# A change to a kernel

A Trainium2 kernel in Tile. Each change is traced through the code before it is run; then its result is given, and at the end why.

## The inputs

From the reference program:

~~~python
D_MODEL = 1024
BATCH = 1
SEQ = 512
DEPTH = 2
GRID_W = 64
CTX_LEN = 256
HEAD_DIM = 64
MIX_W = D_MODEL
Q_BLOCK = 128
ROPE_THETA = 10000.0
DIFF_HEADS = MIX_W // 2 // (2 * HEAD_DIM)
DIFF_QK = DIFF_HEADS * 2 * HEAD_DIM
DIFF_V = DIFF_HEADS * 2 * HEAD_DIM
GQA_HEADS = MIX_W // 2 // HEAD_DIM
GQA_KV_HEADS = max(1, GQA_HEADS // 4)
GQA_GROUP = GQA_HEADS // GQA_KV_HEADS
GQA_Q = GQA_HEADS * HEAD_DIM
GQA_KV_W = GQA_KV_HEADS * HEAD_DIM
AB_Q = DIFF_QK + GQA_Q
AB_KV = DIFF_QK + DIFF_V + 2 * GQA_KV_W
AB_OUT = DIFF_V + GQA_Q
WINDOW = 128
WIN_HEADS = MIX_W // 2 // HEAD_DIM
WIN_KV_HEADS = max(1, WIN_HEADS // 4)
WIN_GROUP = WIN_HEADS // WIN_KV_HEADS
WIN_Q = WIN_HEADS * HEAD_DIM
WIN_KV_W = WIN_KV_HEADS * HEAD_DIM
NA_HEADS = MIX_W // 2 // HEAD_DIM
NA_W = NA_HEADS * HEAD_DIM
NA_ROWS_MAX = 8
NA_COLS = 16
CD_Q = WIN_Q + NA_W
CD_KV = 2 * WIN_KV_W + 2 * NA_W
CD_OUT = WIN_Q + NA_W
N_GROUPS = 4
EXPERTS_PER_GROUP = 8
TOP_K_IN_GROUP = 2
MOE_BLOCK = 128
def setup_inputs(seed=0):
    out = dict(first_inputs(seed))
    for name, value in second_inputs(seed + 1).items():
        if name != "x":
            out[name + "_2"] = value
    return out
def setup_inputs(seed=0):
    import zlib
    import numpy as np
    out = dict(_drawn_inputs(seed))
    spreads = {}
    factors = {'mod_b': 3.254,
     'diff_lambda': 5.607,
     'diff_subln_g': 8.0,
     'gqa_qk_g': 24.886,
     'win_sink': 59.336,
     'na_rpb': 64.0,
     'moe_b_group': 28.322,
     'moe_b_router': 21.578,
     'b_alpha_2': 2.874,
     'gla_norm_g_2': 6.053,
     'b_gate_2': 8.0,
     'post_mix_g_2': 3.43,
     'pre_ffn_g_2': 3.343,
     'post_ffn_g_2': 50.572,
     'ff_conv_b_2': 4.932}
    for name, (base, spread) in spreads.items():
        noise = np.random.default_rng([zlib.crc32(name.encode()), seed]).standard_normal(out[name].shape)
        drawn = base * np.exp(spread * noise) if base else spread * noise
        out[name] = jnp.asarray(drawn.astype(out[name].dtype))
    for name, factor in factors.items():
        out[name] = (out[name] * factor).astype(out[name].dtype)
    return out
~~~

## The kernel

This version passes the check below. Parts that the changes do not touch are left out, as marked.

~~~python
import math
from contextlib import ExitStack
from itertools import chain
import numpy as np
import concourse.bass as bass
import concourse.tile as tile
from concourse import mybir
from concourse.bass import ds
from concourse.masks import make_identity
from concourse._compat import with_exitstack
F32 = mybir.dt.float32
FR = mybir.dt.float32r
BF = mybir.dt.bfloat16
I32 = mybir.dt.int32
AF = mybir.ActivationFunctionType
OP = mybir.AluOpType
# ... lines 17 to 19 left out
P = 128
D = 1024
KC = D // P
NLAT, NCTX = 512, 256
# ... lines 24 to 26 left out
LAM_INIT = 0.8 - 0.6 * math.exp(-0.3 * 0)
class Stream:
# ... lines 29 to 35 stand in the diff
        i = (len(self.raw) - self.skip) % n if n else 0
        new = [pool.tile([P, self.size], F32, name=f"raw{n + j}", bufs=1) for j in range(raws)]
        self.slots, self.skip = new + self.slots[i:] + self.slots[:i], len(self.raw)
# ... lines 39 to 79 stand in the diff
        y = front(i + 1) if i + 1 < n else None
        yield
        back(i, x)
        x = y
class Parts:
    def __init__(self, pool, other):
        self.pool, self.other = pool, other
    def tile(self, shape, dtype, tag, name, **kw):
        pool, tag = self.other.get(tag, (self.pool, tag))
        return pool.tile(shape, dtype, tag=tag, name=name, **kw)
class Kern:
    def __init__(self, ctx, tc, A, dbg):
        self.ctx, self.tc, self.nc, self.A, self.dbg = ctx, tc, tc.nc, A, dbg
    def run(self):
# ... lines 94 to 103 left out
        for layer, nb in ((0, 6), (1, 4)):
            with tc.tile_pool(name=f"a{layer}", bufs=1) as atp:
# ... lines 106 to 110 left out
                ring = xs.enter_context(tc.tile_pool(name=f"ex{layer}", bufs=1, side="right"))
                rt = self.route_tables(ring)
                st = Stream(self, ring, self.expert_plan(layer, rt), 4, 3)
# ... lines 114 to 117 left out
            with tc.tile_pool(name=f"er{layer}", bufs=1) as more:
# ... lines 119 to 125 left out
    def mm3(self, out, lh, ll, rh, rl, start, stop):
        nc = self.nc
# ... lines 128 to 136 stand in the diff
        t = pool.tile([P, n], F32, tag="rs_t", name="rs_t")[:parts]
        m = pool.tile([P, n], F32, tag="rs_m", name="rs_m")[:parts]
        i = pool.tile([P, n], I32, tag="rs_i", name="rs_i")[:parts]
        nc.vector.tensor_scalar(i, v.bitcast(I32), 1, None, op0=OP.logical_shift_right)
        nc.vector.tensor_scalar(y.bitcast(I32), i, -1.0, float(0x5F3759DF), op0=OP.mult, op1=OP.add)
        nc.vector.tensor_scalar_mul(m, v, -0.5)
        for _ in range(3):
# ... lines 144 to 150 left out
    def consts(self):
        nc, tc, ctx, A = self.nc, self.tc, self.ctx, self.A
        cp = ctx.enter_context(tc.tile_pool(name="cp", bufs=1))
# ... lines 154 to 156 left out
    def first_consts(self):
        nc, tc, A = self.nc, self.tc, self.A
        self.cp = cp = self.res_stack.enter_context(tc.tile_pool(name="c1", bufs=1, side="right"))
        self.tri = cp.tile([P, P], BF, name="tri")
        with tc.tile_pool(name="c1t", bufs=1) as tp:
# ... lines 162 to 166 left out
        self.iota_r = cp.tile([P, P], F32, name="iota_r")
        nc.gpsimd.iota(self.iota_r, pattern=[[1, P]], base=0, channel_multiplier=0, allow_small_or_imprecise_dtypes=True)
# ... lines 169 to 173 left out
        self.small = self.res_stack.enter_context(tc.tile_pool(name="small", bufs=2, side="right"))
        self.mcol = cp.tile([P, 2, 2, KC, 2], F32, name="mcol")
    def silu_c(self, ps, pool):
        nc, A, cp = self.nc, self.A, self.cp
# ... lines 178 to 182 left out
        pt = ps.tile([P, 512], F32, tag="aux", name="pt")
        self.transpose(pt[:, :16], sr)
        self.c2 = cp.tile([P, KC, 2, 2], FR, name="c2")
        c2 = pt[:, :16].rearrange("p (w k) -> p k w", w=2)
# ... lines 187 to 201 stand in the diff
            yield
        return pm
    def first_mods(self, st, pool, ps):
        nc, A = self.nc, self.A
        pc = ps.tile([P, KC, 8], F32, tag="aux", name="pc")
        for j in (1, 0):
            row = pool.tile([5, D], F32, tag="row", name="row")
            nc.gpsimd.dma_start(row[4:5], A["mod_b"][0:1, j * D:(j + 1) * D])
            pm = yield from self.mod_products(st, ps)
            for n in range(2):
                nc.scalar.activation(row[:4, n * 512:(n + 1) * 512], pm[n], AF.Copy)
            for k in range(KC):
                self.transpose(pc[:, k, :5], row[:, k * P:(k + 1) * P])
            t = pool.tile([P, KC, 5], F32, tag="cols", name="cols")
            nc.scalar.activation(t, pc[:, :, :5], AF.Copy)
# ... lines 217 to 223 stand in the diff
        def fetch(out, ap):
# ... lines 225 to 231 stand in the diff
                g, b = small("mg"), small("mbb")
# ... lines 233 to 248 stand in the diff
                nc.vector.tensor_scalar_mul(t, t, 1.0 / ALPHA)
# ... lines 250 to 260 left out
                    pc = ps.tile([P, 2, 2, KC], F32, tag="aux", name="pc")
# ... lines 262 to 264 left out
    def normed(self, pool, x, out, eps):
        nc = self.nc
        st = pool.tile([P, 2, 6], F32, tag="ln_st", name="ln_st")
# ... lines 268 to 281 left out
            t = ps.tile([P, 4, P], F32, tag="aux", name="pt")
# ... lines 283 to 312 left out
            t = ps.tile([P, 3, P], F32, tag="aux", name="t")
# ... lines 314 to 317 left out
    def project(self, st, W, b, aT, pm, c0=0):
        for k in range(KC):
            if len(W) <= k // 2:
                W.append(st.get(ahead=st.bufs - 4))
            h, l = W[k // 2]
            tok = slice(b * P, (b + 1) * P)
# ... lines 324 to 330 stand in the diff
    def put_k(self, dh, dl, c):
        self.nc.scalar.activation(dh, c, AF.Copy)
        self.nc.vector.tensor_sub(dl, c, dh)
    def rope_to(self, dst, t, src, cs):
        nc = self.nc
        c, s = cs[:, 0], cs[:, 1]
# ... lines 337 to 340 left out
    def mixer_ab(self, atp):
        nc, tc, A, cp = self.nc, self.tc, self.A, self.cp
        NT, NB = NLAT + NCTX, 6
        with ExitStack() as es:
# ... lines 345 to 348 left out
            mp = ent(tc.tile_pool(name="m0m", bufs=1))
            tbl = ent(tc.tile_pool(name="m0t", bufs=1))
            qp = ent(tc.tile_pool(name="m0q", bufs=2))
            xl = op_.tile([P, 6, NT], F32, tag="oT", name="xl").rearrange("p a t -> p (a t)")
            xc = qp.tile([P, 6, NT], F32, tag="QK", name="xc").rearrange("p a t -> p (a t)")
            x = [(xl if b < 4 else xc)[:, b % 4 * D:(b % 4 + 1) * D] for b in range(NB)]
            xs = ExitStack()
# ... lines 356 to 369 stand in the diff
                    nc.sync.dma_start(x[b], A["x"][0, b * P:(b + 1) * P] if b < 4 else A["ctx"][0, (b - 4) * P:(b - 3) * P])
            xs.close()
            wp = ent(tc.tile_pool(name="m0w", bufs=1))
            st = Stream(self, wp, plan, 4, 6, 768)
            nlam = cp.tile([P, 1], F32, name="nlam")
            with tc.tile_pool(name="m0l", bufs=1) as lp:
# ... lines 376 to 396 left out
                rt = tbl.tile([P, 4, 2, 2, 64], F32, tag="rt", name="rt")
# ... lines 398 to 414 left out
                        t = ps.tile([P, 3, P], F32, tag="aux", name="t")
# ... lines 416 to 422 left out
            def project(u):
# ... lines 424 to 430 left out
                Q = QK[:, 0:nq]
# ... lines 432 to 440 left out
                    pm = ps.tile([P, 512], F32, tag="mm", name="pm")
# ... lines 442 to 498 left out
                    po = ps.tile([P, 512], F32, tag="aux", name="po")
# ... lines 500 to 511 left out
                        t = ps.tile([P, 3, P], F32, tag="aux", name="t")
# ... lines 513 to 525 left out
            def attend_gqa(u):
# ... lines 527 to 536 left out
                def back(i, p):
# ... lines 538 to 540 left out
                    po = ps.tile([P, 512], F32, tag="aux", name="po")
# ... lines 542 to 544 left out
                    rows, ch, tok = slice(o0, o0 + 64), 4 + (u - 4) * 2 + h // 2, slice(b * P, (b + 1) * P)
# ... lines 546 to 552 left out
                for i in range(4 * NB):
# ... lines 554 to 557 left out
                    if u == 5 and i % 4 == 0:
                        self.split(o[0][:, i // 4], o[1][:, i // 4], oT[:, i // 4])
            o = []
            first = project(0)
            for b in range(NB):
# ... lines 563 to 580 stand in the diff
        NT, NB = NLAT + NCTX, 6
        W = 80
        with ExitStack() as es:
            ent = es.enter_context
            op_ = ent(tc.tile_pool(name="m1o", bufs=1))
# ... lines 586 to 601 stand in the diff
            qp = ent(tc.tile_pool(name="m1q", bufs=2))
            t = op_.tile([P, 7 * NLAT], F32, tag="oT", name="t_o")
            ys, at = [t[:, i * D:(i + 1) * D] for i in range(2)], [t[:, i * 512:(i + 1) * 512] for i in (4, 5, 6)]
            t = qp.tile([P, 3584], F32, tag="QK", name="t_qk")
            gate, gain = [t[:, i * D:(i + 1) * D] for i in range(2)], t[:, 2 * D:3 * D]
            bias = qp.tile([P, D], F32, tag="VW", name="bias", bufs=1)
# ... lines 608 to 621 left out
            zero = ap.tile([P, 512], F32, tag="rp", name="zero", bufs=1)[:8]
# ... lines 623 to 633 left out
                        t = ps.tile([P, 3, P], F32, tag="aux", name="t")
# ... lines 635 to 657 left out
                    t = ps.tile([P, 3, P], F32, tag="aux", name="t")
# ... lines 659 to 661 left out
                po = ps.tile([P, 512], F32, tag="aux", name="po")
# ... lines 663 to 678 left out
                    pm = ps.tile([P, 512], F32, tag="mm", name="pm")
# ... lines 680 to 697 left out
            def attend_window(g):
                Q, K, V = ready[g]
                def front(i):
                    b, h = divmod(i, 4)
                    l0, l1 = max(0, b - 1), min(4, b + 2)
                    s0 = 512 - (l1 - l0) * P
                    q = Q[:, h, b * P:(b + 1) * P]
                    s = ps.tile([P, 768], F32, tag="s", name="s")
                    for w in range(2):
                        nc.tensor.matmul(s[:, s0:512], q, K[:, w, l0 * P:l1 * P], start=w == 0, stop=w == 1)
                    for w in range(2):
                        nc.tensor.matmul(s[:, 512:768], q, K[:, w, NLAT:NT], start=w == 0, stop=w == 1)
                    if b > 0:
                        nc.vector.tensor_add(s[:, s0:s0 + P], s[:, s0:s0 + P], wmask[:, 0])
                    if b < 3:
                        nc.vector.tensor_add(s[:, 512 - P:512], s[:, 512 - P:512], wmask[:, 1])
                    return softmax(s, s0, 768, 4 * g + h)
                def back(i, p):
                    b, h = divmod(i, 4)
                    o0 = (h % 2) * 64
                    po = values(p, [V[:, j] for j in [*range(max(0, b - 1), min(4, b + 2)), 4, 5]], o0)
                    nc.scalar.activation(oT[o0:o0 + 64, g * 2 + h // 2, b * P:(b + 1) * P], po, AF.Copy)
                yield from piped(16, front, back)
# ... lines 721 to 725 left out
                KX = qp.tile([P, 2, 2, NCTX], FR, tag="KX", name="KX")
                VX = qp.tile([P, 2, P], F32, tag="V", name="VX")
                VW = qp.tile([P, 4, 2, P], F32, tag="VW", name="VW", bufs=1)
                rp = ap.tile([P, 2, 256], F32, tag="rp", name="rp", bufs=1)
# ... lines 730 to 746 left out
                    pm = ps.tile([P, 512], F32, tag="mm", name="pm")
# ... lines 748 to 770 left out
            def attend_near(u):
                Q, K, KX, VX, VW, rp = ready[2 + u]
                nc.sync.dma_start(rp, A["na_rpb"][:, 2 * u:2 * u + 2])
                bms = {}
                def front(i):
                    g, h = divmod(i, 2)
                    if h == 0:
                        bms[g] = ap.tile([P, 2, 256], F32, tag="bm", name="bm", bufs=1)
                        nc.gpsimd.tensor_add(bms[g], rp, nmask[:, g:g + 1].to_broadcast([P, 2, 256]))
                    q = Q[:, h, g].rearrange("p r i -> p (r i)")
                    s = ps.tile([P, 768], F32, tag="s", name="s")
                    for w in range(2):
                        nc.tensor.matmul(s[:, 0:256], q, K[:, h, w, :, 16 * g:16 * g + 32], start=w == 0, stop=w == 1)
                    for w in range(2):
                        nc.tensor.matmul(s[:, 256:512], q, KX[:, h, w], start=w == 0, stop=w == 1)
                    nc.vector.tensor_add(s[:, 0:256], s[:, 0:256], bms[g][:, h])
                    return softmax(s, 0, 512, None)
                def back(i, p):
                    g, h = divmod(i, 2)
                    hs = slice(h * 64, (h + 1) * 64)
                    po = values(p, [VW[:, g, 0, hs], VW[:, g, 1, hs], VX[:, 0, hs], VX[:, 1, hs]], h * 64)
                    to = lambda t: t[hs, 4 + u, :NLAT].rearrange("p (r g i) -> p g r i", g=4, i=16)[:, g]
                    po = po.rearrange("p (r i) -> p r i", i=16)
                    if u < 3:
                        nc.scalar.activation(to(oT), po, AF.Copy)
                    else:
                        self.split(to(o[0]), to(o[1]), po)
                        if i < 7:
                            self.split(o[0][:, i, :NLAT], o[1][:, i, :NLAT], oT[:, i])
# ... lines 800 to 806 stand in the diff
                n = self.res[:, b]
                self.modulate(n, b, 1, aT, at, ps)
                if b < 4:
# ... lines 810 to 844 stand in the diff
        with ExitStack() as es:
# ... lines 846 to 863 left out
            with tc.tile_pool(name="txl", bufs=2) as lp:
# ... lines 865 to 877 left out
                def back(b, f):
                    fs = [lp.tile([P, KC, P], FR, tag="f" + x, name="f" + x, bufs=1) for x in "hl"]
                    for k0 in (0, 4):
                        t = ps.tile([P, 4, P], F32, tag="aux", name="t")
# ... lines 882 to 884 left out
                    pl = ps.tile([P, 512], F32, tag="aux", name="pl")
# ... lines 886 to 891 left out
                for n in range(2):
                    W = [st.get(), st.get()]
# ... lines 894 to 923 left out
    def tables(self, nb, lg, F, rt, rp, ps):
# ... lines 925 to 970 left out
        both = rp.tile([P, nb, 32], BF, name="both")
# ... lines 972 to 975 left out
        pp = ps.tile([P, 512], F32, tag="aux", name="pp")
# ... lines 977 to 981 left out
        pc = ps.tile([P, 512], F32, tag="aux", name="pc")
# ... lines 983 to 1007 left out
        nc.vector.tensor_copy(rt["reg"][:, 0], base[0:1])
        nc.vector.tensor_copy(rt["reg"][:, 1], pc[0:1, :32])
        rank = rt["rank"]
        for k in range(2):
            nc.vector.tensor_mul(t, oh[:, k], ppv)
            red(rank[:, k, :nb], t, OP.add)
        bt = rp.tile([P, 2, nb, 32], F32, name="bt")
        for k, w in enumerate((w1, w2)):
            nc.vector.tensor_mul(bt[:, k], oh[:, k], bc(w, 32))
# ... lines 1017 to 1027 stand in the diff
        tile_ = lambda name, *sh: rp.tile(list(sh), F32, name=name)
        t = tile_("okt", P, nb, 32)
        for k in range(2):
            nc.vector.tensor_mul(t, oh[:, k], self.iota_r[:, None, 0:32].to_broadcast([P, nb, 32]))
            e = tile_(f"oke{k}", P, nb)
            nc.vector.tensor_reduce(e, t, axis=AX.X, op=OP.add)
            nc.vector.scalar_tensor_tensor(rt["key"][:, k, :nb], e, 1024.0, rt["rank"][:, k, :nb], op0=OP.mult, op1=OP.add)
            nc.vector.tensor_copy(rt["val"][:, k, :nb, 0], self.tok1[:, :nb])
            nc.vector.tensor_scalar_add(rt["val"][:, k, :nb, 1], pos[:, k], 1.0)
            nc.vector.tensor_copy(rt["val"][:, k, :nb, 2], ws[k])
        p = ps.tile([P, 512], F32, tag="aux", name="po")
# ... lines 1039 to 1044 left out
        n = tile_("on", 32, 1)
# ... lines 1046 to 1048 left out
        p = ps.tile([P, 512], F32, tag="aux", name="po")
        nc.tensor.matmul(p[:32, 0:1], self.tri[:32, :32], nbf, start=True, stop=True)
        first = tile_("ofirst", 32, 1)
        nc.vector.tensor_copy(first, p[:32, 0:1])
        last = tile_("olast", 32, 1)
# ... lines 1054 to 1062 left out
        p = ps.tile([P, 512], F32, tag="aux", name="po")
        pv = p[:, :3 * (nj + 1)].rearrange("p (a j) -> p a j", a=3)
        nc.tensor.matmul(p[:, :3 * (nj + 1)], self.ones_b[:32], r.rearrange("p a j -> p (a j)"), start=True, stop=True)
        nc.vector.tensor_scalar(rt["je"][0:1, :nj], pv[0:1, 0, :nj], 31.0, None, op0=OP.min)
        nc.vector.tensor_copy(rt["je"][0:1, 15:16], pv[0:1, 2, 0:1])
        t = tile_("oj", P, nj)
        nc.vector.tensor_sub(t, self.iota_r[:, 0:nj], pv[:, 1, :nj])
        nc.vector.tensor_scalar(t, t, 1.0, 128.0, op0=OP.add, op1=OP.mult)
# ... lines 1071 to 1088 stand in the diff
        nc, tc, A = self.nc, self.tc, self.A
        nt = nb * P
        with ExitStack() as es:
            ent = es.enter_context
            ps = ent(tc.tile_pool(name="exps", bufs=2, space=PSUM))
            xg1 = ent(tc.tile_pool(name="exg", bufs=1))
            xp = ent(tc.tile_pool(name="exx", bufs=2))
            xg = [xg1.tile([P, D], F32, name=f"xg{i}") for i in range(3)]
# ... lines 1097 to 1104 left out
            def rows(e, move):
                with tc.issue_after(st.last):
                    start, n = (nc.values_load(rt["reg"][0:1, i, e:e + 1], engines=[mybir.EngineType.SP],
                                               min_val=0, max_val=2 * nt) for i in range(2))
                    done = []
# ... lines 1110 to 1120 left out
            def gather(x, gi):
                nc.gpsimd.indirect_dma_start(out=x, out_offset=None, in_=self.f_d[:nt],
                                             in_offset=bass.IndirectOffsetOnAxis(ap=gi, axis=0),
                                             bounds_check=nt - 1, oob_is_err=False)
            def turn(x):
                xs = [xp.tile([P, KC, P], FR, tag="x" + v, name="x" + v) for v in "hl"]
                for i in (0, 4):
                    t = ps.tile([P, 4, P], F32, tag="t", name="t")
                    for j in range(4):
                        self.transpose(t[:, j], x[:, (i + j) * P:(i + j + 1) * P])
                    self.split(xs[0][:, i:i + 4], xs[1][:, i:i + 4], t)
                return xs
            def up(xs, W):
                pms = []
                for i in range(2):
                    pm = ps.tile([P, 512], F32, tag=f"u{i}", name="pm")
                    for k in range(KC):
                        if k % 4 == 0:
                            w = W()
                        self.mm3(pm, xs[0][:, k], xs[1][:, k], w[0][:, k % 4], w[1][:, k % 4], k == 0, k == KC - 1)
                    pms.append(pm)
                sg = xp.tile([P, 512], F32, tag="sg", name="sg")
                nc.scalar.activation(sg, pms[0], AF.Silu)
                nc.vector.tensor_mul(sg, sg, pms[1])
                return sg
            def turn_up(sg):
                t = ps.tile([P, 4, P], F32, tag="t", name="t")
                for j in range(4):
                    self.transpose(t[:, j], sg[:, j * P:(j + 1) * P])
                gs = [xp.tile([P, 4, P], FR, tag="g" + v, name="g" + v) for v in "hl"]
                self.split(*gs, t)
                return gs
            def down(gs, W, sw):
                ys = xp.tile([P, D], F32, tag="ys", name="ys")
                pms = [ps.tile([P, 512], F32, tag="y", name="py") for _ in range(2)]
                for k in range(4):
                    if k % 2 == 0:
                        w = W()
                    for n in range(2):
                        c = slice(n * 512, (n + 1) * 512)
                        self.mm3(pms[n], gs[0][:, k], gs[1][:, k], w[0][:, k % 2, c], w[1][:, k % 2, c], k == 0, k == 3)
                for n in range(2):
                    c = slice(n * 512, (n + 1) * 512)
                    nc.scalar.activation(ys[:, c], pms[n], AF.Copy, scale=sw)
                    if layer == 1:
                        nc.gpsimd.tensor_mul(ys[:, c], ys[:, c], gate[:, c])
                return ys
# ... lines 1168 to 1180 stand in the diff
                    if gs:
                        ys = down(gs, get, rt["sw"][:, e - 1:e])
                    if e < 32:
                        gs_ = turn_up(sg)
# ... lines 1185 to 1187 left out
                    if e in range(4, 4 + 2 * nb, 2):
                        r = self.res[:, e // 2 - 2]
                        nc.gpsimd.tensor_mul(r, r, gb[:, 0])
# ... lines 1191 to 1224 stand in the diff
                        extra(js[-1] + 1)
            extra(0)
    def products(self, layer, out, b, k, add):
        kw = {"compute_op": OP.add} if add else {}
        self.nc.gpsimd.indirect_dma_start(out=out, out_offset=None, in_=self.y_d[:2 * (NLAT if layer else NLAT + NCTX)],
                                          in_offset=bass.IndirectOffsetOnAxis(ap=self.pos[:, k, b:b + 1], axis=0), **kw)
    def combine(self, layer, b, y=None, gate=None):
# ... lines 1232 to 1252 left out
    def turned(self, n, b, hT, pt):
        for k0 in (0, 4):
# ... lines 1255 to 1258 left out
            self.split(hT[0][:, k0:k0 + 4, tok], hT[1][:, k0:k0 + 4, tok], t)
    def second(self):
        nc, tc, A = self.nc, self.tc, self.A
        w_in = A["w_in_2"][0]
        plan = []
# ... lines 1264 to 1273 stand in the diff
            for c in (1552, 2064, 2576):
                cols(w_in, c + c0, 256)
        for h in range(4):
            if h % 2 == 0:
# ... lines 1278 to 1284 stand in the diff
                cols(A["w_branch_2"][0, g], d * 256, 256)
        rows(A["w_mix_out_2"][0], 2)
        for c in range(0, 22 * P, 256):
            cols(A["w_ff_gate_2"][0], c, 256)
            cols(A["w_ff_up_2"][0], c, 256)
        rows(A["w_ff_down_2"][0], 2)
        with tc.tile_pool(name="sbw", bufs=1) as wp:
# ... lines 1292 to 1294 left out
        pm = self.ps.tile([P, 512], F32, tag="mm", name="pm")
# ... lines 1296 to 1298 left out
    def proj(self, w, tok, pm, c=0):
# ... lines 1300 to 1302 left out
    def second_body(self):
        nc, tc, A = self.nc, self.tc, self.A
        ws, proj_T = self.ws, self.proj_T
        with ExitStack() as es:
# ... lines 1307 to 1311 left out
            self.hTl = hTl = hp.tile([P, KC, 512], FR, tag="hl", name="hTl")
            with tc.tile_pool(name="sbx", bufs=2) as xp:
# ... lines 1314 to 1329 left out
                    self.turned(n, b, (hTh, hTl), lambda: ps.tile([P, 4, P], F32, tag="aux", name="pt"))
# ... lines 1331 to 1337 left out
                return tuple(pool.tile([P, 4, 512], FR, name=f"y{x}") for x in "hl")
# ... lines 1339 to 1347 left out
            if "s_yT" in self.dbg:
                with tc.tile_pool(name="sbd", bufs=1) as dp:
# ... lines 1350 to 1371 left out
                            pb = ps.tile([P, 512], F32, tag="mm", name="pb")
# ... lines 1373 to 1430 left out
    def out_rows(self, lhs, kc, gname, dst, xp, then=None):
        nc, tc, A = self.nc, self.tc, self.A
# ... lines 1433 to 1468 left out
        nc, A = self.nc, self.A
# ... lines 1470 to 1504 left out
                pm = ps.tile([P, 512], F32, tag="mm", name="pm")
# ... lines 1506 to 1509 left out
        nc, tc, A = self.nc, self.tc, self.A
# ... lines 1511 to 1541 left out
                pa = ps.tile([P, 2, 256], F32, tag="aux", name="pa")
# ... lines 1543 to 1565 left out
                        pe = ps.tile([P, 3, P], F32, tag="aux", name="pe")
# ... lines 1567 to 1578 left out
                        Pl = g2.tile([P, 512], F32, tag="P", name="Pl")
# ... lines 1580 to 1588 left out
                        pg = ps.tile([P, 512], F32, tag="aux", name="pg")
# ... lines 1590 to 1597 left out
                ko = g2.tile([P, 4, P], F32, tag="P", name="ko")
                nc.vector.tensor_mul(ko, blk(k), EX[:, 8])
                pt = ps.tile([P, 512], F32, tag="aux", name="pt")
# ... lines 1601 to 1618 left out
                    pz = ps.tile([P, 512], F32, tag="aux", name="pz")
# ... lines 1620 to 1631 left out
                sq = g2.tile([P, 4, P], F32, tag="P", name="sq")
# ... lines 1633 to 1644 left out
                pt = ps.tile([P, 512], F32, tag="aux", name="pt")
# ... lines 1646 to 1649 left out
        nc, tc, A = self.nc, self.tc, self.A
# ... lines 1651 to 1683 left out
            def project(h):
                QK = {}
                if h % 2:
                    V = ready[h - 1][0]
                else:
                    V = dp.tile([P, 3, 4, 256], F32, tag="V", name="V", bufs=2)
                ready[h] = V, QK
                for g in range(3 if h % 2 == 0 else 0):
                    w = ws.get()
                    for b in range(0, 4, 2):
                        pm = ps.tile([P, 512], F32, tag="mm", name="pm")
                        for i in range(2):
                            proj(w, slice((b + i) * P, (b + i + 1) * P) if g == 0 else slice(b + i, 512, 4), pm, i * 256)
                        nc.scalar.activation(V[:, g, b:b + 2], pm.rearrange("p (b e) -> p b e", b=2), AF.Copy)
                        yield
                for g in range(3):
                    w = ws.get()
                    for qk in range(2):
                        pm = proj_T(w, qk * P)
                        xs = d2.tile([P, 512], F32, tag="xs", name="xs")
                        nc.scalar.activation(xs[0:64], pm[64:128], AF.Copy, scale=sc if qk == 0 else 1.0)
                        nc.scalar.activation(xs[64:128], pm[0:64], AF.Copy, scale=sc if qk == 0 else 1.0)
                        o = dp.tile([P, 512], F32, tag=f"qk{g}{qk}", name="qk", bufs=2)
                        if qk == 0:
                            nc.vector.scalar_tensor_tensor(o, pm, sc, cos, op0=OP.mult, op1=OP.mult)
                        else:
                            nc.vector.tensor_mul(o, pm, cos)
                        nc.gpsimd.tensor_mul(xs, xs, sin)
                        nc.gpsimd.tensor_add(o, o, xs)
                        QK[g, qk] = o
                        yield
# ... lines 1715 to 1737 left out
                        t = ps.tile([P, 3, P], F32, tag="aux", name="t")
# ... lines 1739 to 1741 left out
                    po = ps.tile([P, 512], F32, tag="aux", name="po")
# ... lines 1743 to 1757 left out
def body(es, tc, A, dbg=None):
# ... lines 1759 to 1797 left out
    row = k // 32 - p // 16 + 7
# ... lines 1799 to 1807 left out
    arrays, A = {}, {}
    for name, a in data.items():
        arrays["in_" + name] = a
        A[name] = nc.dram_tensor("in_" + name, a.shape, mybir.dt.from_np(a.dtype), kind="ExternalInput").ap()
# ... lines 1812 to 1816 left out
~~~

## The check

Each version is built for the chip and then run in the instruction-level simulator with its race detector on. The run must end, and the outputs must be finite and agree with the reference within bounds. A version can fail by a data race, a semaphore race, a deadlock, NaN or inf, wrong values, a read of memory that it has not written, or a refusal by the build. The simulator fills memory that was never written with NaN and refuses most reads of bytes that still belong to an earlier tile. Tile gives a tile its slot at its first write; tiles of one tag take their slots in the order in which the code first writes them, while other ready work may be reordered; a deadlock over slots is found when the kernel is built. The race detector takes semaphore waits and drains, with what follows from them, as order. Queue order serves between TensorE's matmuls and transposes, except in the row-tile case below; on another engine it does not order a compute instruction's write after an earlier compute instruction's read, whatever the distance. It also counts as data races, when nothing orders them, two engines on one PSUM bank and 32-partition quadrant, reads included; two matmuls from different row tiles of one tiling mode into one bank and quadrant; and two Pool instructions in which different Q7 cores both read or both write the same 16 partitions, the cores being counted from each operand's start partition. A wait on an engine's compute instruction covers its earlier compute instructions. Most reads of SBUF or PSUM bytes last written under another tensor's name are refused, padding included.

## Change 1, to the kernel above

~~~diff
--- before.py
+++ after.py
@@ -29,7 +29,7 @@
     def __init__(self, kern, pool, plan, raws, bufs, size=2048):
         self.kern, self.pool, self.plan, self.bufs, self.size = kern, pool, plan, bufs, size
         self.raw, self.done, self.used = [], [], 0
-        self.slots = []
+        self.slots, self.last = [], None
         self.more(pool, raws)
     def more(self, pool, raws):
         n = len(self.slots)
@@ -39,41 +39,39 @@
         self.load()
     def load(self):
         while len(self.raw) < min(len(self.plan), len(self.done) + len(self.slots)):
-            srcs, cond, _ = self.plan[len(self.raw)]
-            k, n = srcs[0].shape[1], sum(s.shape[2] for s in srcs)
-            t = self.slots[(len(self.raw) - self.skip) % len(self.slots)]
-            t = t[:, :k * n].rearrange("p (k n) -> p k n", k=k)
-            c = 0
-            with self.kern.tc.issue_after(self.last) if cond else ExitStack():
-                kw = {"cond": cond()} if cond else {}
+            srcs, *cond = self.plan[len(self.raw)]
+            with self.kern.tc.issue_after(self.last) if cond and self.last else ExitStack():
+                if callable(srcs):
+                    srcs = srcs()
+                kw = {"cond": cond[0]()} if cond else {}
+                k, n = srcs[0].shape[1], sum(s.shape[2] for s in srcs)
+                t = self.slots[(len(self.raw) - self.skip) % len(self.slots)]
+                t = t[:, :k * n].rearrange("p (k n) -> p k n", k=k)
+                c = 0
                 for s in srcs:
                     self.last = self.kern.nc.sync.dma_start(t[:, :, c:c + s.shape[2]], s, **kw).ins
                     c += s.shape[2]
             self.raw.append(t)
-    def get(self, ahead=1):
+    def get(self, ahead=1, keep=0):
         i = self.used
-        while len(self.done) < min(len(self.plan), i + ahead + 1):
-            t, engine = self.raw[len(self.done)], self.plan[len(self.done)][2]
+        while len(self.done) < min(len(self.plan) - keep, i + ahead + 1):
+            t = self.raw[len(self.done)]
             hl = []
             for x in "hl":
                 v = self.pool.tile([P, self.size], FR, tag="w" + x, name="w" + x, bufs=self.bufs)
                 hl.append(v[:, :t.shape[1] * t.shape[2]].rearrange("p (k n) -> p k n", k=t.shape[1]))
-            self.kern.split(*hl, t, engine)
+            self.kern.split(*hl, t)
             self.done.append(hl)
             self.load()
         self.used += 1
         return self.done[i]
 def both(main, fill, each=1, times=1):
-    fill = iter(fill)
     for i, _ in enumerate(main):
         if i % each == each - 1:
             for _ in range(times):
                 next(fill, None)
     for _ in fill:
         pass
-def some(steps, n):
-    for _, x in zip(range(n), steps):
-        yield x
 def piped(n, front, back):
     x = front(0)
     for i in range(n):
@@ -128,9 +126,9 @@
         nc.tensor.matmul(out, lh, rh, start=start, stop=False)
         nc.tensor.matmul(out, lh, rl, start=False, stop=False)
         nc.tensor.matmul(out, ll, rh, start=False, stop=stop)
-    def split(self, h, l, x, engine=None):
+    def split(self, h, l, x):
         self.nc.scalar.activation(h, x, AF.Copy)
-        (engine or self.nc.vector).tensor_sub(l, x, h)
+        self.nc.vector.tensor_sub(l, x, h)
     def rsqrt(self, pool, v, n, parts=P):
         nc = self.nc
         y = pool.tile([P, n], F32, tag="rs_y", name="rs_y")[:parts]
@@ -187,15 +185,19 @@
         self.split(self.c2[:, :, 0], self.c2[:, :, 1], c2)
     def mod_plan(self, layer, rows, n):
         w = self.A["mod_w"][layer]
-        return [([w[k * P:(k + 1) * P, c:c + n].rearrange("(k p) n -> p k n", p=P)], None, None if n == D else self.nc.gpsimd)
+        return [([w[k * P:(k + 1) * P, c:c + n].rearrange("(k p) n -> p k n", p=P)],)
                 for j in rows for k in range(KC) for c in range(j * D, (j + 1) * D, n)]
-    def mod_products(self, st, ps):
-        pm = [ps.tile([P, 512], F32, tag="mm", name="pm")[:4] for _ in range(2)]
+    def mod_products(self, st, ps, tag="mm"):
+        if tag == "mm":
+            pm = [ps.tile([P, 512], F32, tag="mm", name="pm")[:4] for _ in range(2)]
+        else:
+            t = ps.tile([P, 2, 512], F32, tag=tag, name="pm")
+            pm = [t[:4, n] for n in range(2)]
         for k in range(KC):
             c = self.c2[:, k].rearrange("p x w -> p (x w)")
             for n in range(2):
                 if n == 0 or st.size < D:
-                    h, l = st.get(ahead=min(4, st.bufs - 1))
+                    h, l = st.get()
                 i = slice(n * 512, (n + 1) * 512) if st.size >= D else slice(0, 512)
                 self.nc.tensor.matmul(pm[n], c, h[:, 0, i], start=k == 0, stop=False)
                 self.nc.tensor.matmul(pm[n][:2], c[:, :2], l[:, 0, i], start=False, stop=k == KC - 1)
@@ -217,7 +219,7 @@
             m = self.mcol[:, 0, j]
             nc.vector.scalar_tensor_tensor(m, t[:, :, 0:2], float(j), t[:, :, 2:4], op0=OP.add, op1=OP.add)
             nc.vector.tensor_add(m, m, t[:, :, 4:5].to_broadcast([P, KC, 2]))
-    def mod_rows(self, rows, st, pool, ps):
+    def mod_rows(self, layer, rows, st, pool, ps, tag="mm"):
         nc, A = self.nc, self.A
         small = lambda name, n=1: pool.tile([16, n, P], F32, tag=name, name=name)
         half = lambda ap: ap.rearrange("(k p) -> k p", p=P)
@@ -225,7 +227,7 @@
             for w in range(2):
                 nc.gpsimd.dma_start(out[8 * w:8 * w + 8, 0], half(ap))
         flat = lambda ap: ap.rearrange("w (k p) -> (w k) p", p=P)
-        for layer, j in rows:
+        for j in rows:
             bias = small("mb")
             fetch(bias, A["mod_b"][layer, j * D:(j + 1) * D])
             if j in (0, 3):
@@ -233,16 +235,16 @@
                 l, i = (0, 1) if j == 0 else (layer, 0)
                 fetch(g, A["ln_g"][l, i])
                 fetch(b, A["ln_b"][l, i])
-            pm = yield from self.mod_products(st, ps)
+            pm = yield from self.mod_products(st, ps, tag)
+            row = pool.tile([4, D], F32, tag="row", name="row")
+            for n in range(2):
+                nc.scalar.activation(row[:, n * 512:(n + 1) * 512], pm[n], AF.Copy)
             raw = self.raw_d[layer * 6 + j]
-            for n in range(2):
-                row = pool.tile([4, 512], F32, tag="row", name="row")
-                nc.scalar.activation(row, pm[n], AF.Copy)
-                nc.gpsimd.dma_start(raw[:, n * 512:(n + 1) * 512], row)
+            nc.gpsimd.dma_start(raw, row)
             hl = small("mhl", 2)
             for x in range(2):
                 nc.gpsimd.dma_start(hl[:, x], flat(raw[2 * x:2 * x + 2]))
-            t = small("ms") if j in (1, 4) else hl[:, 0:1]
+            t = small("ms" if j in (1, 4) else "mt")
             nc.vector.scalar_tensor_tensor(t, hl[:, 0:1], 1.0 if j in (1, 4) else 0.0, hl[:, 1:2], op0=OP.add, op1=OP.add)
             nc.vector.tensor_add(t, t, bias)
             if j in (2, 5):
@@ -324,7 +326,7 @@
             self.mm3(pm[:, c0:384], aT[0][:, k, tok], aT[1][:, k, tok], h[:, k % 2, c0:], l[:, k % 2, c0:], k == 0, k == KC - 1)
     def unit_plan(self, w, cols):
         w = w.rearrange("(k p) n -> p k n", p=P)
-        return [([w[:, k:k + 2, c:c + n] for c, n in cols], None, None) for k in range(0, KC, 2)]
+        return [([w[:, k:k + 2, c:c + n] for c, n in cols],) for k in range(0, KC, 2)]
     def put_q(self, dst, c):
         self.nc.scalar.activation(dst, c, AF.Copy)
         self.nc.vector.tensor_sub(dst[64:], c[64:], dst[64:])
@@ -356,14 +358,12 @@
             xp = xs.enter_context(tc.tile_pool(name="m0x", bufs=1))
             self.silu_c(ps, xp)
             first = Stream(self, xp, self.mod_plan(0, (1, 0), D), 6, 3, D)
-            plan, rows = [], ((0, 2), (0, 4), (0, 3), (0, 5), (1, 1), (1, 0))
+            plan = []
             for u in range(6):
                 g = u - 4
                 plan += self.unit_plan(A["ab_w_in"][0], [(u * P, P), (1024 + u * P, P), (1536 + u * P, P)] if u < 4 else
                                        [(512 + g * 256, 256), (2048 + g * 64, 64), (2176 + g * 64, 64)])
-                if u:
-                    plan += self.mod_plan(rows[u - 1][0], rows[u - 1][1:], 512)
-            plan += self.mod_plan(rows[5][0], rows[5][1:], 512)
+            plan += self.mod_plan(0, (2, 4, 3, 5), 512) + self.mod_plan(1, (1, 0), 512)
             for i, _ in enumerate(self.first_mods(first, xp, ps)):
                 if 8 <= i < 8 + NB:
                     b = i - 8
@@ -563,18 +563,16 @@
                 at = [ap.tile([P, 768], F32, tag="p0", name="at", bufs=2)[:, :512] for _ in range(2)]
                 self.modulate(x[b], b, 0, aT, at, ps)
                 next(first)
-            both(first, ())
-            mods = self.mod_rows(rows, st, mp, ps)
+            both(first, iter(()))
             oT = op_.tile([P, 6, NT], F32, tag="oT", name="oT")
             for u in range(6):
                 if u == 5:
                     o += [atp.tile([P, KC, NT], FR, tag=x, name="o" + x) for x in "hl"]
-                fill = chain(project(u + 1) if u < 5 else (), some(mods, 8))
+                fill = project(u + 1) if u < 5 else chain(self.mod_rows(0, (2, 4, 3, 5), st, mp, ps), self.mod_rows(1, (1, 0), st, mp, ps))
                 if u < 4:
-                    both(attend_diff(u), fill, 1, 3)
+                    both(attend_diff(u), fill)
                 else:
-                    both(attend_gqa(u), fill, 1)
-            both(mods, ())
+                    both(attend_gqa(u), fill, *((4, 1) if u < 5 else (1, 2)))
         return o
     def mixer_cd(self, atp):
         nc, tc, A, cp = self.nc, self.tc, self.A, self.cp
@@ -586,16 +584,15 @@
             aT = [atp.tile([P, KC, NT], FR, tag=x, name="aT" + x) for x in "hl"]
             ps = ent(tc.tile_pool(name="m1ps", bufs=2, space=PSUM))
             wp = ent(tc.tile_pool(name="m1w", bufs=1))
-            plan, rows = [], ((1, 2), (1, 4), (1, 3), (1, 5))
+            plan = []
             for g in range(2):
                 plan += self.unit_plan(A["cd_w_in"][0], [(g * 256, 256), (1024 + g * 64, 64), (1152 + g * 64, 64)])
+                if g == 0:
+                    plan += self.mod_plan(1, (2, 4, 3, 5), 512)
             for u in range(4):
                 c = u * P
                 plan += self.unit_plan(A["cd_w_in"][0], [(512 + c, P), (1280 + c, P), (1792 + c, P)])
-                if u:
-                    plan += self.mod_plan(1, rows[u - 1][1:], 512)
-            plan += self.mod_plan(1, rows[3][1:], 512)
-            st = Stream(self, wp, plan, 3, 5, 768)
+            st = Stream(self, wp, plan, 4, 5, 768)
             vn_d = self.dramp.tile([8, W, 512], F32, name="vn_d")
             cpool = ent(tc.tile_pool(name="m1c", bufs=1))
             ap = ent(tc.tile_pool(name="m1p", bufs=2))
@@ -800,7 +797,10 @@
                 yield from piped(8, front, back)
             Ws = [st.get() for _ in range(4)]
             first = project_window(0, Ws)
+            mods = self.mod_rows(1, (2, 4, 3, 5), st, Parts(cpool, {"row": (qp, "KX"), "mhl": (qp, "KX"), "mt": (qp, "KX")}), ps, "s")
             self.combine(0, 0, ys[0], gate[0])
+            for _ in range(16):
+                next(mods)
             for b in range(NB):
                 if b + 1 < NB:
                     self.combine(0, b + 1, ys[(b + 1) % 2], gate[int(b + 1 >= 4)])
@@ -810,35 +810,43 @@
                     nc.gpsimd.tensor_mul(n, n, gain)
                     nc.gpsimd.tensor_add(n, n, bias)
                 next(first)
-            both(first, ())
-            mods = self.mod_rows(rows, st, cpool, ps)
+                for _ in range(2):
+                    next(mods, None)
+            both(first, mods)
             oT = op_.tile([P, KC - 1, NLAT], F32, tag="oT", name="oT")
             o = []
             for u in range(6):
                 if u == 5:
                     o += [atp.tile([P, KC, NT], FR, tag=x, name="o" + x) for x in "hl"]
+                fill = iter(()) if u == 5 else project_window(1) if u == 0 else project_near(u - 1)
                 if u < 2:
-                    both(attend_window(u), project_near(0) if u else project_window(1), 2)
+                    both(attend_window(u), fill, 3)
                 else:
-                    both(attend_near(u - 2), chain(project_near(u - 1) if u < 5 else (), some(mods, 8)), 1, 2)
-            both(mods, ())
+                    both(attend_near(u - 2), fill)
         return o
     def expert_plan(self, layer, rt):
         A = self.A
         w_out = A["ab_w_out" if layer == 0 else "cd_w_out"][0].rearrange("(k p) n -> p k n", p=P)
-        plan = [([w_out[:, k:k + 4, n:n + 512]], None, None) for n in (0, 512) for k in (0, 4)]
+        plan = [([w_out[:, k:k + 4, n:n + 512]],) for n in (0, 512) for k in (0, 4)]
         def w13(e):
-            return [([A[w][layer, e].rearrange("(k p) n -> p k n", p=P)[:, k:k + 4]], has_rows(e), None)
+            return [([A[w][layer, e].rearrange("(k p) n -> p k n", p=P)[:, k:k + 4]], *has_rows(e))
                     for w in ("moe_w1", "moe_w3") for k in (0, 4)]
         def has_rows(e):
             reg = lambda: self.nc.values_load(rt["reg"][0:1, 1, e:e + 1], engines=[mybir.EngineType.SP], min_val=0, max_val=768) > 0
-            return reg if e > 2 else None
+            return (reg,) if e > 2 else ()
         for e in range(33):
             if e < 32:
                 plan += w13(e)
             if e:
-                plan += [([A["moe_w2"][layer, e - 1].rearrange("(k p) n -> p k n", p=P)[:, k:k + 2]], has_rows(e - 1), None) for k in (0, 2)]
+                plan += [([A["moe_w2"][layer, e - 1].rearrange("(k p) n -> p k n", p=P)[:, k:k + 2]], *has_rows(e - 1)) for k in (0, 2)]
+        for j in range(2):
+            plan += self.extra_plan(layer, rt, j)
         return plan
+    def extra_plan(self, layer, rt, j):
+        load = lambda i, most: self.nc.values_load(rt["je"][0:1, i:i + 1], engines=[mybir.EngineType.SP], min_val=0, max_val=most)
+        piece = lambda name, k, n: lambda: [self.A[name][layer, ds(load(j, 31), 1)][0].rearrange("(k p) n -> p k n", p=P)[:, k:k + n]]
+        more = lambda: load(15, 15) > j
+        return [(piece(name, k, 4), more) for name in ("moe_w1", "moe_w3") for k in (0, 4)] + [(piece("moe_w2", k, 2), more) for k in (0, 2)]
     def to_experts(self, layer, nb, o, st, rt):
         nc, tc, A, res = self.nc, self.tc, self.A, self.res
         nw = 2 if nb > 4 else 1
@@ -1017,11 +1025,13 @@
         pl = ps.tile([P, 512], F32, tag="aux", name="psl")
         for b in range(nb):
             for k in range(2):
-                a = rp.tile([P, P], F32, tag="am", name="am", bufs=3)
+                a = rp.tile([P, P], F32, tag="am", name="am", bufs=2)
                 nc.vector.tensor_scalar(a, self.iota_r, rank[:, k, b:b + 1], None, op0=OP.is_equal)
                 nc.tensor.matmul(pl[:, :32], a, bt[:, k, b], start=b == 0 and k == 0, stop=b == nb - 1 and k == 1)
         nc.vector.tensor_copy(rt["sw"], pl[:, :32])
         self.overflow_tables(nb, rt, oh, pos, (w1, w2), cum[:, nb], rp, ps)
+        for j in range(2):
+            self.extra_slots(nb, rt, j, rt["ex"][j], rp, ps.tile([P, 512], F32, tag="aux", name="pe"))
     def overflow_tables(self, nb, rt, oh, pos, ws, total, rp, ps):
         nc = self.nc
         nj = self.n_extra(nb)
@@ -1071,18 +1081,25 @@
         nc.vector.scalar_tensor_tensor(rt["jk"][:, :nj], pv[:, 0, :nj], 1024.0, t, op0=OP.mult, op1=OP.add)
     def n_extra(self, nb):
         return 2 * nb * P // 129
-    def slot_tables(self, pl, gi, si, sw, rp):
+    def extra_slots(self, nb, rt, j, out, rp, p):
         nc = self.nc
+        gi, si, sw = out
+        for b in range(nb):
+            for k in range(2):
+                a = rp.tile([P, P], F32, tag="am", name="am", bufs=2)
+                nc.vector.tensor_scalar(a, self.iota_r, rt["jk"][:, j:j + 1], rt["key"][:, k, b:b + 1], op0=OP.add, op1=OP.is_equal)
+                nc.tensor.matmul(p[:, :3], a, rt["val"][:, k, b], start=b == 0 and k == 0, stop=b == nb - 1 and k == 1)
         t = rp.tile([P, 2], F32, tag="st", name="st")
-        nc.vector.tensor_scalar(t, pl[:, 0:2], 0.0, 1e6, op0=OP.is_equal, op1=OP.mult)
-        nc.vector.scalar_tensor_tensor(gi, pl[:, 0:1], -1.0, t[:, 0:1], op0=OP.add, op1=OP.add)
-        nc.vector.scalar_tensor_tensor(si, pl[:, 1:2], -1.0, t[:, 1:2], op0=OP.add, op1=OP.add)
-        nc.vector.tensor_copy(sw, pl[:, 2:3])
+        nc.vector.tensor_scalar(t, p[:, 0:2], 0.0, 1e6, op0=OP.is_equal, op1=OP.mult)
+        nc.vector.scalar_tensor_tensor(gi, p[:, 0:1], -1.0, t[:, 0:1], op0=OP.add, op1=OP.add)
+        nc.vector.scalar_tensor_tensor(si, p[:, 1:2], -1.0, t[:, 1:2], op0=OP.add, op1=OP.add)
+        nc.vector.tensor_copy(sw, p[:, 2:3])
     def route_tables(self, pool):
         return {
             "lg": pool.tile([P, 6, 36], F32, name="rt_lg"), "rank": pool.tile([P, 2, 6], F32, name="rt_rank"),
             "reg": pool.tile([1, 2, 32], I32, name="rt_reg"), "sw": pool.tile([P, 32], F32, name="rt_sw"),
             "key": pool.tile([P, 2, 6], F32, name="rt_key"), "val": pool.tile([P, 2, 6, 3], F32, name="rt_val"),
+            "ex": [[pool.tile([P, 1], t, name=f"rt_ex{j}{i}") for i, t in enumerate((I32, I32, F32))] for j in range(2)],
             "je": pool.tile([1, 16], I32, name="rt_je"), "jk": pool.tile([P, 16], F32, name="rt_jk"),
         }
     def experts(self, layer, nb, st, rt):
@@ -1168,13 +1185,15 @@
             for e in range(2):
                 fetch(e)
             E = mybir.EngineType
-            get = lambda: st.get(ahead=2)
+            get = lambda: st.get(ahead=2, keep=12)
             with tc.manual_schedule(engines={E.PE, E.Activation, E.DVE}):
                 xs, gs = turn(xg[0]), None
                 for e in range(33):
                     if e < 32:
                         if e + 2 < 32:
                             fetch(e + 2)
+                        else:
+                            gather(xg[(e + 2) % 3], rt["ex"][e - 30][0])
                         sg = up(xs, get)
                         if e + 1 < 32:
                             xs = turn(xg[(e + 1) % 3])
@@ -1191,34 +1210,23 @@
                         nc.gpsimd.tensor_add(r, r, gb[:, 1])
             nex = nc.values_load(rt["je"][0:1, 15:16], min_val=0, max_val=self.n_extra(nb))
             def slots(j):
-                p = ps.tile([P, 512], F32, tag="y", name="pj")
-                for b in range(nb):
-                    for k in range(2):
-                        a = xp.tile([P, P], F32, tag="sg", name="aj")
-                        nc.vector.tensor_scalar(a, self.iota_r, rt["jk"][:, j:j + 1], rt["key"][:, k, b:b + 1],
-                                                op0=OP.add, op1=OP.is_equal)
-                        nc.tensor.matmul(p[:, :3], a, rt["val"][:, k, b], start=b == 0 and k == 0, stop=b == nb - 1 and k == 1)
-                gi = xp.tile([P, 1], I32, tag="gi", name="gi")
-                si = xp.tile([P, 1], I32, tag="si", name="si")
-                sw = xp.tile([P, 1], F32, tag="sw", name="sw")
-                self.slot_tables(p, gi, si, sw, xp)
-                gather(xg[j % 3], gi)
-                return si, sw
+                out = [xp.tile([P, 1], t, tag=f"ex{i}", name="ex") for i, t in enumerate((I32, I32, F32))]
+                self.extra_slots(nb, rt, j, out, xp, ps.tile([P, 512], F32, tag="y", name="pj"))
+                gather(xg[(32 + j) % 3], out[0])
+                return out
             def extra(j):
                 js = [i for i in (j, j + 1) if i < self.n_extra(nb)]
                 with tc.If(nex > j):
-                    plan = []
-                    for i in js:
-                        e = nc.values_load(rt["je"][0:1, i:i + 1], engines=[mybir.EngineType.SP], min_val=0, max_val=31)
-                        w = lambda name: A[name][layer, ds(e, 1)][0].rearrange("(k p) n -> p k n", p=P)
-                        plan += [([w(x)[:, k:k + 4]], None, None) for x in ("moe_w1", "moe_w3") for k in (0, 4)]
-                        plan += [([w("moe_w2")[:, k:k + 2]], None, None) for k in (0, 2)]
-                    s = Stream(self, st.pool, plan, 0, st.bufs)
-                    s.slots = st.slots
-                    s.load()
-                    tables = [slots(i) for i in js]
-                    for i, (si, sw) in zip(js, tables):
-                        y = down(turn_up(up(turn(xg[i % 3]), s.get)), s.get, sw)
+                    if j == 0:
+                        s, tables = st, rt["ex"]
+                        s.last = None
+                    else:
+                        s = Stream(self, st.pool, sum((self.extra_plan(layer, rt, i) for i in js), []), 0, st.bufs)
+                        s.slots = st.slots
+                        s.load()
+                        tables = [slots(i) for i in js]
+                    for i, (_, si, sw) in zip(js, tables):
+                        y = down(turn_up(up(turn(xg[(32 + i) % 3]), s.get)), s.get, sw)
                         nc.gpsimd.indirect_dma_start(out=self.y_d[:2 * nt], out_offset=bass.IndirectOffsetOnAxis(ap=si, axis=0),
                                                      in_=y, in_offset=None, bounds_check=2 * nt - 1, oob_is_err=False)
                     if js[-1] + 1 < self.n_extra(nb):
@@ -1264,10 +1272,10 @@
         def cols(w, c0, n):
             for c in range(c0, c0 + n, 256):
                 m = min(256, c0 + n - c)
-                plan.append(([w[:, c:c + m].rearrange("(k p) n -> p k n", p=P)], None, None))
+                plan.append(([w[:, c:c + m].rearrange("(k p) n -> p k n", p=P)],))
         def rows(w, step):
             for k in range(0, w.shape[0], step * P):
-                plan.append(([w[k:k + step * P].rearrange("(k p) n -> p k n", p=P)], None, None))
+                plan.append(([w[k:k + step * P].rearrange("(k p) n -> p k n", p=P)],))
         for c0, n in ((0, 512), (1536, 16), (512, 512), (1024, 512)):
             cols(w_in, c0, n)
         for c0 in (0, 256):
@@ -1278,7 +1286,7 @@
                 for c in (6160, 6672, 7184):
                     cols(w_in, c + h * P, 256)
             for cs in ((3088, 4624), (3600, 5136), (4112, 5648)):
-                plan.append(([w_in[:, c + h * P:c + (h + 1) * P].rearrange("(k p) n -> p k n", p=P) for c in cs], None, None))
+                plan.append(([w_in[:, c + h * P:c + (h + 1) * P].rearrange("(k p) n -> p k n", p=P) for c in cs],))
         for d in range(4):
             for g in range(3):
                 cols(A["w_gate_2"][0], g * D + d * 256, 256)
~~~

### Trace

1. Hunks in order.
   - `Stream.__init__`: `self.last = None`. `load`: plan entries become `(srcs, *cond)`, `srcs` may be callable, and everything sits inside the `issue_after` block. `get`: gains `keep`; `split` loses `engine`, so its `tensor_sub` is always on Vector.
   - `both` loses `iter(fill)`; `some` is removed.
   - `mod_plan` and `unit_plan` give one-tuples. `mod_products` can take PSUM tag `"s"` and calls `st.get()` with ahead 1.
   - `mod_rows`: layer parameter, `row` is `[4, D]`, one DMA to `raw`, new tag `"mt"`.
   - `mixer_ab`: the mod pieces follow all the units and run beside `attend_gqa(5)`.
   - `mixer_cd`: 64 mod pieces sit after the first unit, raws 3→4, small tiles go into `KX`, pm goes into `"s"`.
   - `expert_plan`: 12 extra entries. `extra_slots` replaces `slot_tables`; `rt["ex"]` is new; `am` goes 3→2 in `rp` and is new in `xp`.
   - `experts`: `keep=12`, gathers at e=30 and e=31, `extra(0)` reuses `st`. `second`: one-tuples.

2. Plan tuples. Every printed producer is converted: `mod_plan`, `unit_plan`, the `w_out` line, `w13`, the w2 lines, `cols`, `rows` and the `cs` line. `*has_rows(e)` expands to nothing or to one callable, and `cond[0]()` calls it. An unconditional entry gives `cond == []`, so there is no `issue_after`. In the `extra_plan` entries the lambdas bind `j`, `name`, `k` and `n` as arguments of their maker, so no late binding occurs.

3. `both` without `iter`. Is each printed `fill` an iterator? `iter(())`, generators and `chain` are. `next(fill, None)` works on all of them. Callers in left-out lines are not printed and cannot be checked; the same holds for `some`.

4. Expert stream counts. The main plan is 4 + 32·4 + 32·2 = 196 and the extras bring it to 208. The main loop calls `up` (4 gets) and `down` (2 gets) 32 times, 192 in all, plus 4 from `to_experts`, so the last index is 195. At i=195 the limit is `min(208 - 12, 198)` = 196, so `done[195]` exists and no extra is split inside `manual_schedule`. In `extra(0)` `used` is 196, and two rounds of 4+2 gets end at 207. The w1/w3/w2 order of `extra_plan` matches `up` then `down`. This closes.

5. Loads of the extras. `load` runs to `len(done) + len(slots)`, so some extras load outside the `If`. Who writes `je`? `overflow_tables` writes `je[:, :nj]` with nj 11 or 7, and `je[15]`; the indices used are 0, 1 and 15. With no extras, `op0=OP.min` with 31.0 bounds the expert index, and the DMA is conditioned on `load(15,15) > j`. A skipped DMA leaves an older weight in a slot written before. With nex=1 the j=1 round multiplies stale finite weights by a zero `sw` and its scatter index is about 1e6, dropped by `bounds_check`. Inside the `If`, `s.last = None` prevents a dependency edge to an instruction outside it. The `j >= 2` branch builds a new Stream with `last` None, then shares `st.slots`. Closed.

6. `extra_slots` with j beyond the real blocks. For nex=0, `pv[0]` should count 32 experts, so `jk` is about 32768+128 and keys reach at most 31·1024+767 = 32511. No match follows, `p` is 0, and `gi` is 0−1+1e6. The instructions are those of the old `slots` and `slot_tables`: Vector reads one PSUM input, and both pointer scalars are fp32. The accumulation group starts at `b == 0 and k == 0` in its own `p` tile, and columns 0:3 are written before being read. `rt_ex` is written in `tables`, before the gathers. In `tables`, `pl` is copied to `rt["sw"]` before the next `aux` tile is needed.

7. Gathers at e=30 and e=31. `xg[32 % 3]` = `xg[2]`, last read by `turn(xg[29 % 3])` in trip 28. `xg[33 % 3]` = `xg[0]`, last read for expert 30 in trip 29. Both reads precede in program order, and Tile tracks the write after them. The extra turns use `(32 + i) % 3`, which agrees. j=2 uses `xg[1]` and j=3 uses `xg[0]`, gathered after their earlier turns. Rows skipped by the bounds check keep the buffer's old data. Closed.

8. `mod_products` under tag `"s"`. `[P, 2, 512]` F32 is 4096 B, two banks. The score tile of 768 floats is 3072 B and pads to two banks as well, so two buffers stay at four banks; with `mm` and `aux` at two each that is eight. `t[:4, 0]` and `t[:4, 1]` are different banks. By the Trainium skill's PSUM page a starting matmul clears bits over its whole bank and the quadrants it writes; each bank has one group, started at k=0 over `[:4]` with `[:2]` added after, so neither half clears the other.

9. Split slots in `mixer_cd`, the tightest place. `bufs` is 5. `Ws` holds indices 0 to 3, and the fourth `get` with ahead 1 also splits index 4. The first mod `get` has i=4 and asks for 6 done, so index 5 wants a sixth tile while `Ws` is held through all six blocks. Does this lock? Slots come from a free pool at first write, so index 5 need not take index 0's slot; it may take index 4's. Index 4's readers are the mod matmuls, which are written after split 5 but need only `c2`, a free `"s"` tile and index 4. They are ready, and may be issued ahead of the waiting split. Then 5 follows, then 6, and so to index 67, one slot at a time. A middle trip, i=30, repeats this with 31. The last mod `get` prefetches index 68, the next unit's first piece. `wl` behaves alike. No `Ws` reader waits on the mods, so no cycle forms. This section is not under `manual_schedule` in the printed lines.

10. `KX` as scratch. Slot size is 2·2·256·4 = 4096 B; `row` is 4096 B, `mhl` 1024 and `mt` 512. Order per row: `row`, `mhl`, `mt`, with two slots. `row` is free after its DMA to `raw`, so `mt` can take that slot; `mhl` is free after the `scalar_tensor_tensor`. For j=4, `ms` stays in `cpool`. Are mods over before `project_near` allocates the real `KX`? `both(first, mods)` exhausts them first: 16 steps ahead, 12 in the block loop, the rest there. Their DRAM round trip through `raw` is a tracked dependency.

11. Mods beside `combine(0, …)`. Do they overwrite values the blocks read? `modulate(n, b, 1, …)` needs layer 1 rows 1 and 0, finished in `mixer_ab`; the new rows are 2, 4, 3 and 5 into `raw_d[6 + j]`. The final destination lines are left out.

12. `mixer_ab`. `project` uses ahead 2 with four held tiles, which is the six buffers. At u=5 no projection remains, so both `mm` tiles belong to the mods. The second `mod_rows` runs j=1 then j=0 in one generator, so `ms` carries. `o` reuses `aT`'s slots after `project(5)` has been exhausted.

13. Space. In `mixer_cd` one more raw is +3072 B; `row` (2048) and `mhl` (1024) leave `cpool`, so the sum is level. `m0m` gains 2560 B and `exx` about 1 KiB. Totals cannot be formed from the printed lines.

14. Weighing. No certain fault was met. The riskiest new access is the split of mod pieces with only one free slot of five; the free-pool allocation and the readiness of index 4's matmuls close it. Remaining doubts are the small space growth in `m0m`, unseen callers of `both`, and a conditional DMA with a register address. The forecast is a pass.

Verdict before the run: it passes the check (chance of passing: 74 in 100).

### Result

The version passed the check.

## Why change 1 passed

A near version deadlocked:

~~~text
DeadlockException: Deadlock detected!
Tile wh_15755 (needed by I-15473, BassTileConditionalBlock from kernel.py::1219) is waiting for a slot of tag 'wh' (without tag= or offset=, a tile's tag is its name) of pool 'ex0' (bufs=3); only 2 of that tag's slots are held (by wh_15056, wh_15093), but this control-flow block can't start until as many are free as its body uses.
If the tiles on a line above must be live at the same time, raise bufs= for their tag or give some of them another tag.
  line 1821, in kernel: with tile.TileContext(nc) as tc:
~~~

From that version to this one:

~~~diff
--- before.py
+++ after.py
@@ -53,7 +53,7 @@
                     c += s.shape[2]
             self.raw.append(t)
-    def get(self, ahead=1):
+    def get(self, ahead=1, keep=0):
         i = self.used
-        while len(self.done) < min(len(self.plan), i + ahead + 1):
+        while len(self.done) < min(len(self.plan) - keep, i + ahead + 1):
             t = self.raw[len(self.done)]
             hl = []
@@ -1186,5 +1186,5 @@
                 fetch(e)
             E = mybir.EngineType
-            get = lambda: st.get(ahead=2)
+            get = lambda: st.get(ahead=2, keep=12)
             with tc.manual_schedule(engines={E.PE, E.Activation, E.DVE}):
                 xs, gs = turn(xg[0]), None
~~~

The weakest place is the hand-over of one `Stream` from the main loop to `extra(0)`, which reads it inside `tc.If(nex > j)`. The main plan has 4 + 128 + 64 = 196 entries and the extras bring it to 208.

The near version has `get = lambda: st.get(ahead=2)`. At i=194 its limit is 197, and at i=195 it is 198, so extras 196 and 197 are split before the `If`, while their readers are inside it. That is two `wh` tiles. The message reports just this: pool `ex0`, `bufs=3`, 2 slots held, needed by a `BassTileConditionalBlock`.

The deciding rule comes from the message: the block "can't start until as many are free as its body uses". The body splits further tiles and opens the next `If` with `extra(js[-1] + 1)`; with two of the three slots held only one is free. The message names `wh_15056` and `wh_15093`; that they are entries 196 and 197 is likely, since the counts agree.

`keep=12` makes the limit `min(208 - 12, ...)` = 196. Every extra is then split inside the block, where `s.get` has `keep=0`, and the two rounds of six reach entry 207. Raw loads may still run ahead, since the `raw` tiles are fixed tiles.

On a chip. No chip run of this version is shown, and a pass in the simulator leaves that open.

The trace in hindsight. The forecast was right. Step 4 decided it: 196 and 208 recount, and "no extra is split inside `manual_schedule`" is the fact that matters. It did not give the slot rule for a control-flow block that makes this count decisive.

Step 7 is false at "j=3 uses `xg[0]`": (32 + 3) % 3 = 2, so it is `xg[2]`; the conclusion stands, because `turn` and `gather` share the index.

Step 14 ranked the five-slot split of step 9 as riskiest; the near version's run shows the `If` hand-over was at least as exposed. Step 9 rested on free-pool allocation letting index 4's matmuls go ahead, and the pass settles that no deadlock arises there. It also settles the space doubt of step 13, and the unseen callers in step 3.

To carry over. When a prefetching stream continues into a Tile `If`, count the tiles first written before the block but read inside it, and check that, with their slots held, an `If` nested in it that splits tiles of its own still has as many of the tag's slots free as its body uses.
